# A change to a kernel

A Trainium2 kernel in raw Bass. Each change is traced through the code before it is run; then its result is given, and at the end why.

## The inputs

From the reference program:

~~~python
D_MODEL = 1024
BATCH = 1
SEQ = 256
DEPTH = 2
CHUNK = 64
N_MIXERS = 2
NORM_EPS = 1e-6
ATTN_HEADS = 16
ATTN_KV_HEADS = 4
ATTN_HEAD_DIM = 64
ATTN_GROUP = ATTN_HEADS // ATTN_KV_HEADS
ATTN_WINDOW = 128
WINDOW_CHUNKS = ATTN_WINDOW // CHUNK
ROPE_THETA = 10000.0
ATTN_IN_DIM = (ATTN_HEADS + 2 * ATTN_KV_HEADS) * ATTN_HEAD_DIM
HGRN_HEADS = 8
HGRN_KEY_DIM = D_MODEL // HGRN_HEADS
HGRN_VAL_DIM = D_MODEL // HGRN_HEADS
HGRN_IN_DIM = 4 * D_MODEL
PEER_HEADS = 8
PEER_N_KEYS = 128
PEER_N_EXPERTS = PEER_N_KEYS * PEER_N_KEYS
PEER_TOPK = 16
PEER_QUERY_DIM = 256
PEER_HALF = PEER_QUERY_DIM // 2
PEER_BLOCK = 128
N_ATTN_LAYERS = (DEPTH + N_MIXERS - 1) // N_MIXERS
N_HGRN_LAYERS = DEPTH // N_MIXERS
kernel_name = "hybrid_swa_hgrn2_peer_trunk"
_drawn_inputs = setup_inputs
def setup_inputs(seed: int = 0) -> dict:
    key = jax.random.key(seed)
    ks = jax.random.split(key, 16)
    f32 = jnp.float32
    nrm = lambda k, shape, scale: jax.random.normal(k, shape, f32) * scale
    return {
        'x': nrm(ks[0], (BATCH, SEQ, D_MODEL), 1.0),
        'mixer_norm': 1.0 + nrm(ks[1], (DEPTH, D_MODEL), 0.01),
        'attn_w_in': nrm(ks[2], (N_ATTN_LAYERS, D_MODEL, ATTN_IN_DIM), D_MODEL ** -0.5),
        'attn_sinks': nrm(ks[3], (N_ATTN_LAYERS, ATTN_HEADS), 0.5),
        'attn_w_out': nrm(ks[4], (N_ATTN_LAYERS, ATTN_HEADS * ATTN_HEAD_DIM, D_MODEL), (ATTN_HEADS * ATTN_HEAD_DIM) ** -0.5),
        'hgrn_w_in': nrm(ks[5], (N_HGRN_LAYERS, D_MODEL, HGRN_IN_DIM), D_MODEL ** -0.5),
        'hgrn_lb_raw': nrm(ks[6], (N_HGRN_LAYERS, HGRN_HEADS * HGRN_KEY_DIM), 0.5),
        'hgrn_out_norm': 1.0 + nrm(ks[7], (N_HGRN_LAYERS, HGRN_VAL_DIM), 0.01),
        'hgrn_w_out': nrm(ks[8], (N_HGRN_LAYERS, D_MODEL, D_MODEL), D_MODEL ** -0.5),
        'ffn_norm': 1.0 + nrm(ks[9], (DEPTH, D_MODEL), 0.01),
        'peer_w_q': nrm(ks[10], (DEPTH, D_MODEL, PEER_HEADS * PEER_QUERY_DIM), D_MODEL ** -0.5),
        'peer_sub_keys': nrm(ks[11], (DEPTH, PEER_HEADS, 2, PEER_N_KEYS, PEER_HALF), PEER_HALF ** -0.5),
        'peer_u': nrm(ks[12], (DEPTH, PEER_N_EXPERTS, D_MODEL), D_MODEL ** -0.5),
        'peer_v': nrm(ks[13], (DEPTH, PEER_N_EXPERTS, D_MODEL), D_MODEL ** -0.5),
        'final_norm': 1.0 + nrm(ks[14], (D_MODEL,), 0.01),
    }
def setup_inputs(seed=0):
    import zlib
    import numpy as np
    out = dict(_drawn_inputs(seed))
    spreads = {}
    factors = {'mixer_norm': 6.552,
     'attn_sinks': 8.0,
     'hgrn_out_norm': 42.442,
     'ffn_norm': 25.16,
     'peer_sub_keys': 2.669,
     'peer_u': 2.932,
     'final_norm': 33.047}
    for name, (base, spread) in spreads.items():
        noise = np.random.default_rng([zlib.crc32(name.encode()), seed]).standard_normal(out[name].shape)
        drawn = base * np.exp(spread * noise) if base else spread * noise
        out[name] = __import__('jax').numpy.asarray(drawn.astype(out[name].dtype))
    for name, factor in factors.items():
        out[name] = (out[name] * factor).astype(out[name].dtype)
    return out
~~~

## The kernel

This version passes the check below. Parts that the changes do not touch are left out, as marked.

~~~python
from contextlib import ExitStack
import numpy as np
import concourse.bass as bass
from concourse import mybir
F32 = mybir.dt.float32
U32 = mybir.dt.uint32
U8 = mybir.dt.uint8
ALU = mybir.AluOpType
ACT = mybir.ActivationFunctionType
AX = mybir.AxisListType.X
P = 128
TILES = 2
D = 1024
KT = D // P
EPS = 1e-6
HALF = 512
ITERS = 4
GQ, HD = 4, 64
QK = (GQ + 1) * HD
AW = (GQ + 2) * HD
AIN = KT * AW
# ... lines 22 to 25 left out
PH, KEYS, TOPK = 8, 128, 16
# ... lines 27 to 30 left out
RHC = RH * 2
RING = 8
# ... lines 33 to 59 left out
THIRD = (Pair(spread((20, 31)), 31, 32, spread((33, 38)) + (39, 42, 44, 46, 47), 43),
         Pair(spread((24, 30)), 30, 31, spread((32, 36)) + (37,) + spread((39, 43)) + (54,), 44),
         Pair(spread((11, 26)), 26, 27, tuple(range(28, 47, 2)), 41))
FOURTH = (Pair(spread((50, 66)), 66, 67, (68,) + spread((70, 73), (75, 80)) + (88,), 85),
# ... lines 64 to 70 stand in the diff
        self.engine, self.done, self.n = engine, done, 0
    def restart(self):
        self.engine.sem_clear(self.done)
        self.n = 0
# ... lines 75 to 82 left out
def bands(ap, n):
    return ap.rearrange("p (n w) -> p n w", n=n)
# ... lines 85 to 118 left out
def trunk(nc, x, cos, sin, masks_attn, masks_hgrn, ident_in, place_in, gains, mixer_gain, sinks, lb_raw, out_gain,
          attn_in, attn_out, hgrn_in, hgrn_out, route_w, experts, out):
    with ExitStack() as ctx:
# ... lines 122 to 125 left out
        def sem(name):
            return ctx.enter_context(nc.semaphore(name))
        ring = sb("ring", [P, RING * 2 * D])
        wmix = sb("wmix", [P, UNIT_HOMES + 1, 2 * D])
        wroute = sb("wroute", [P, ITERS, (KT + 1) * RHC * P])
        h = sb("h", [P, TILES, D])
        xn = sb("xn", [P, TILES, D])
        xTs = sb("xTs", [P, 2, KT, P])
# ... lines 134 to 147 left out
        ss = sb("ss", [P, 1])
# ... lines 149 to 152 left out
        rstd = sb("rstd", [P, 1])
        warm = sb("warm", [P, 2])
        rroute = sb("rroute", [P, TILES])
# ... lines 156 to 167 left out
        picks = sb("picks", [P, RHC, TOPK * TOPK])
        zeros = picks[:].rearrange("p c w -> p (c w)")
        grids = picks[:].bitcast(U32)
        cand, crest = picks[:, 0:RH, 0:PAIRS], picks[:, RH:RHC, 0:PAIRS]
# ... lines 172 to 182 left out
        def cut(room):
            at = [0]
            def part(words):
                at[0] += words
                assert at[0] <= room.shape[-1]
                return room[:, at[0] - words:at[0]]
            return part
        mix = sb("mix", [P, 3336])
        part = cut(mix)
        qkT_a = part(3 * P)
        vA = bands(part(ITERS * HD), ITERS)
        kA = bands(part(ITERS * CHUNK), ITERS)
        mx, mxs, nm, sink_d, sink_e, den, den_s, rden = (bands(part(2 * GQ), 2) for _ in range(8))
        cos_t, sin_t = bands(part(TILES * HD), TILES), bands(part(TILES * HD), TILES)
        amask = part(128 + 192)
        stash = bands(part(ITERS * AW), ITERS)
        part = cut(mix)
        hkq = part(4 * P)
        hk, hq = hkq[:, 0:2 * P], hkq[:, 2 * P:4 * P]
        sufpre = part(4 * P)
        suf, pre = sufpre[:, 0:2 * P], sufpre[:, 2 * P:4 * P]
        kq = bands(part(2 * 4 * P), 2)
        scT = part(2 * P)
        state = bands(part(ITERS * 2 * P), ITERS)
        hss = part(2)
# ... lines 208 to 221 stand in the diff
        pT = xTs[:, 0].rearrange("p k t -> p (k t)")
        prob = xn[:, 1].rearrange("p (g s) -> p g s", g=GQ)
        a_oT_slots, a_on_slots = prob[:, 0:2, CHUNK:CHUNK + P], prob[:, 2:4, CHUNK:CHUNK + P]
# ... lines 225 to 233 left out
        def a_oT(n):
            return a_oT_head if n < ITERS else a_oT_slots
        def in_fours(tile, k):
            return bands(xn[:, tile], HH)[:, :, k * P:(k + 1) * P]
# ... lines 238 to 253 left out
        acc = ps("acc", [P, D])
        y = ps("y", [P, D])
# ... lines 256 to 258 left out
        x0_in, x1_in, ident_sem = sem("x0_in"), sem("x1_in"), sem("ident_sem")
        rope_in, early_in, late_in = sem("rope_in"), sem("early_in"), sem("late_in")
        gain_in, gainT_in, gain_ready, gain_kept = sem("gain_in"), sem("gainT_in"), sem("gain_ready"), sem("gain_kept")
        wattn0_in = [sem(f"wattn0_in{g}") for g in range(ITERS)]
        wattn0_rest = sem("wattn0_rest")
        wout0_in = [sem(f"wout0_in{g}") for g in range(ITERS)]
        whgrn_in = [sem(f"whgrn_in{k}") for k in range(UNIT_PLACES)]
        whgrn_out_in = sem("whgrn_out_in")
        wroute_in = [sem(f"wroute_in{k}") for k in range(ITERS)]
        slot_in = [sem(f"slot_in{k}") for k in range(RING)]
# ... lines 269 to 275 stand in the diff
        half_rows, half_square, half_out = sem("half_rows"), sem("half_square"), sem("half_out")
        dots_ready, diag_ready, slots_free = sem("dots_ready"), sem("diag_ready"), sem("slots_free")
# ... lines 278 to 284 stand in the diff
        a_o, a_on_ready, a_oT_ps, a_oT_ready = sem("a_o"), sem("a_on_ready"), sem("a_oT_ps"), sem("a_oT_ready")
        a_outproj = sem("a_outproj")
        h_proj, h_act, h_gs, h_odd = sem("h_proj"), sem("h_act"), sem("h_gs"), sem("h_odd")
        h_factors, h_score = sem("h_factors"), sem("h_score")
        h_decayed, h_decayedT_ps, h_decayedT = sem("h_decayed"), sem("h_decayedT_ps"), sem("h_decayedT")
        h_o, h_sq, h_ims, h_rstd = sem("h_o"), sem("h_sq"), sem("h_ims"), sem("h_rstd")
        h_on_ready, h_oT_ps, h_oT_ready = sem("h_on_ready"), sem("h_oT_ps"), sem("h_oT_ready")
        h_outproj, unit_moved = sem("h_outproj"), sem("unit_moved")
        r_proj, r_qT, r_score, r_top = sem("r_proj"), sem("r_qT"), sem("r_score"), sem("r_top")
        r_done, r_gate, g_shift, g_exp = sem("r_done"), sem("r_gate"), sem("g_shift"), sem("g_exp")
        ROPE = ((cos_t, cos), (sin_t, sin))
        EARLY = ((amask, masks_attn), (sink_t[:], sinks.to_broadcast([P, 4 * GQ])))
# ... lines 297 to 303 stand in the diff
            if place < UNIT_HOMES:
                return wmix[:, place]
            if place == MOVED_PLACE:
                return wroute[:, 1, 0:2 * D]
# ... lines 308 to 316 stand in the diff
            return ring[:, k * 2 * D + D:(k + 1) * 2 * D]
        def own_tile(p):
            return p % 2
        def norm_at(p, tail):
            return 2 * p + 2 + tail
        def evacuations(p):
            return 2 * p + 1
        def banks0(g):
            return (ab[:, 0], ab[:, 1], cbank[:]) if g % 2 == 0 else (acc[:, 0:HALF], acc[:, HALF:D], rbank[:])
        def ahead_bank(g):
            return (acc[:, 0:HALF], acc[:, HALF:D], rbank[:], cbank[:])[g]
# ... lines 328 to 347 left out
        def _(sp):
            def load_unit(x):
                place, (j, half) = UNIT_PLACE[x], unit_part(x)
                tile, i = x // 16, x // 4 % ITERS
                if x < UNIT_HOMES:
                    sp.wait_ge(a_outproj, ITERS + 1 + x)
                elif place < UNIT_HOMES:
                    sp.wait_ge(h_proj, last_use_of_place(x) + 1)
                elif place == MOVED_PLACE:
                    sp.wait_ge(r_score, CHUNKS + 4)
                else:
                    sp.wait_ge(r_score, CHUNKS + (6 if place < UNIT_HOMES + 2 else 5))
                sp.dma_start(unit_weights(place), hgrn_in[heads_at(tile, i) * 2 + j][:, half * 2 * D:(half + 1) * 2 * D]).then_inc(whgrn_in[place], 16)
            def load_hgrn_out(tile, i):
                n = tile * ITERS + i
                if n > 0:
                    sp.wait_ge(h_outproj, n)
                else:
                    sp.wait_ge(a_outproj, 2 * ITERS)
                sp.dma_start(bands(wmix[:, UNIT_HOMES], HH), hgrn_out[heads_at(tile, i)]).then_inc(whgrn_out_in, 16)
            def load_route(layer, pair):
                if layer and pair == 0:
                    sp.wait_ge(r_score, CHUNKS + 3)
                elif layer and pair == 1:
# ... lines 372 to 381 stand in the diff
                for i in range(ITERS):
                    r = q - HEAD - HGRN_PERIOD * i
                    if r == 37 and i < ITERS - 1:
                        load_hgrn_out(tile, i + 1)
            sp.dma_start(h[:, 0], x[0]).then_inc(x0_in, 16)
            for to, of in ROPE:
                sp.dma_start(to, of).then_inc(rope_in, 16)
            half = AIN // 2
            sp.dma_start(win0(0)[:, 0:half], attn_in[0][:, 0:half]).then_inc(wattn0_in[0], 16)
            sp.dma_start(win0(0)[:, half:AIN], attn_in[0][:, half:AIN]).then_inc(wattn0_rest, 16)
            sp.wait_ge(x0_in, 16)
            sp.dma_start(win0(1), attn_in[1]).then_inc(wattn0_in[1], 16)
            sp.wait_ge(wattn0_rest, 16)
            sp.dma_start(win0(2), attn_in[2]).then_inc(wattn0_in[2], 16)
            sp.wait_ge(wattn0_in[1], 16)
            sp.dma_start(win0(3), attn_in[3]).then_inc(wattn0_in[3], 16)
            sp.dma_start(h[:, 1], x[1]).then_inc(x1_in, 16)
            sp.wait_ge(wattn0_in[2], 16)
            for g in range(ITERS):
# ... lines 401 to 415 stand in the diff
                    elif p == 2 and q == 15:
                        load_route(1, 3)
                    elif p == 2 and q == 36:
                        load_route(1, 2)
# ... lines 420 to 426 left out
                    if p == 3 and q == 5:
                        sp.wait_ge(norm_done, norm_at(3, 0) + 1)
                        sp.dma_start(out[0], xn[:, 0]).then_inc(out_done, 16)
            sp.wait_ge(norm_done, norm_at(3, 1) + 1)
            sp.dma_start(out[1][:, HALF:D], xn[:, 1, HALF:D]).then_inc(out_done, 16)
            sp.wait_ge(out_done, 16 * (TILES + 1))
        @block.gpsimd
        def _(pool):
# ... lines 435 to 437 left out
            pool.wait_ge(xT_ps, 4)
            pool.memset(prob[:, :, 0:CHUNK], 0.0).then_inc(cleared, 1)
            for n in range(PHASES * PER):
                q, k = n % PER, slot_of(n)
                if n == 0:
                    pool.wait_ge(first_eight_done, 1)
                elif n == TOPK // 2:
# ... lines 445 to 452 stand in the diff
                    pool.wait_ge(slots_free, tensor_rows(n - RING) + 1)
                late = n - PHASES * PER + 2
                if late < 0:
                    pool.indirect_dma_start(
                        out=ring[:, k * 2 * D:(k + 1) * 2 * D], out_offset=None, in_=experts,
# ... lines 458 to 468 left out
                ).then_inc(late_v[j], 16)
        @block.scalar
        def _(act):
# ... lines 472 to 479 stand in the diff
            def warm_table(k):
                act.wait_ge(warm_ready, 1)
                act.activation(warm[:, 1:2], warm[:, 0:1], ACT.Sqrt)
            def exps(n, w, source, to):
                g2 = n % 2
                act.wait_ge(a_nm, n + 1)
                for g in range(GQ):
                    act.activation(to(g), source(g), ACT.Exp, bias=nm[:, g2, g:g + 1], accum_out=den[:, g2, g:g + 1])
                act.activation(sink_e[:, g2], sink_d[:, g2], ACT.Exp).then_inc(a_exp, 1)
            def v0(g):
                act.wait_ge(a_proj, g + 1)
                copy(vA[:, g], banks0(g)[0][:, QK:AW]).then_inc(a_v, 1)
# ... lines 492 to 495 left out
            def exp0(g):
                side = sm[:, g % 2 * HALF:(g % 2 + 1) * HALF]
                exps(g, P, lambda c: bands(side, GQ)[:, c], lambda c: bands(side, GQ)[:, c])
            def pT0(g):
                act.wait_ge(a_pT_ps, g + 1)
                copy(pT_head[:, g % 2 * HALF:(g % 2 + 1) * HALF], banks0(g)[1]).then_inc(a_pT_act, 1)
            def oT0(g):
# ... lines 503 to 509 stand in the diff
                if r == 13:
                    act.wait_ge(a_qkT_ps, n + 1)
                    copy(qkT(n), ab[:, 1, 0:3 * P]).then_inc(a_qkT, 1)
# ... lines 513 to 520 left out
                elif r == 32:
                    act.wait_ge(a_oT_ps, n + 1)
                    copy(a_oT(n), bands(ab[:, 0, 256:512], 2)).then_inc(a_oT_ready, 1)
            def hgrn(tile, i, r):
                n = tile * ITERS + i
                if r == 14:
# ... lines 527 to 529 left out
                    act.activation(bands(xn[:, tile], HH)[:, :, 0:2 * P], ab[:, :, 0:2 * P], ACT.Tanh, scale=0.5)
# ... lines 531 to 537 left out
                elif r == 25 and tile == 0:
                    act.wait_ge(h_decayedT_ps, i + 1)
                    copy(k_decayedT(tile), bands(cbank[:, 0:2 * P], HH)).then_inc(h_decayedT, 1)
                elif r == 27:
                    act.wait_ge(h_o, n + 1)
                    for j in range(HH):
                        last = act.activation(h_on(tile)[:, j], cbank[:, 256 + j * P:256 + (j + 1) * P], ACT.Square, scale=0.5,
                                              accum_out=hss[:, j:j + 1])
# ... lines 546 to 551 left out
                elif r == 32:
                    act.wait_ge(h_oT_ps, n + 1)
                    copy(h_oT(tile), bands(cbank[:, 0:2 * P], HH), scale=ogain4[:]).then_inc(h_oT_ready, 1)
            def route_copy(u, c):
# ... lines 556 to 558 left out
                elif u % UNITS == 1:
                    copy(rqT[:, 2:4], bands(ab[:, 0], RHC)[:, 2:4]).then_inc(r_qT, 1)
                else:
                    copy(rqT[:], bands(rbank[:], RHC)).then_inc(r_qT, 1)
            def route_exp(u):
                hs, tile = heads_of(u), own_tile(u // UNITS)
                act.wait_ge(g_shift, u + 1)
                act.activation(ge[:, hs], cvs[:, hs], ACT.Exp, scale=rroute[:, tile:tile + 1]).then_inc(g_exp, 1)
# ... lines 567 to 582 left out
            def beside(p, q):
                tile = 1 - own_tile(p)
                if q == 2 and p:
                    act.wait_ge(h_ready, evacuations(p))
                    norm_squares(norm_at(p, 0), tile)
                elif q == 3 and p:
                    norm_sqrt(norm_at(p, 0), rstd[:])
                elif q == 6 and p == 3:
                    act.wait_ge(norm_done, norm_at(3, 0) + 1)
# ... lines 592 to 598 stand in the diff
                elif p == 0 and q == FIRST_HEAD_ONE[3] + 2:
                    route_exp(1)
                elif q == 85 and p == 0:
# ... lines 602 to 615 left out
                if p == 1 and FIRST_MOVE <= q < FIRST_MOVE + MOVES:
                    s = slice((q - FIRST_MOVE) * 2 * D // MOVES, (q - FIRST_MOVE + 1) * 2 * D // MOVES)
# ... lines 618 to 620 left out
                if q == MIXED + 2:
                    act.wait_ge(h_ready, evacuations(p) + 1)
                    norm_squares(norm_at(p, 1), tile)
                elif q == MIXED + 5:
                    norm_sqrt(norm_at(p, 1), rroute[:, tile:tile + 1])
# ... lines 626 to 637 left out
            for to, of in EARLY:
                act.dma_start(to, of).then_inc(early_in, 16)
            warm_table(0)
            act.wait_ge(x0_in, 16)
            norm_squares(0, 0)
            norm_sqrt(0, rstd[:])
# ... lines 644 to 661 left out
            pT0(3)
            act.wait_ge(x1_in, 16)
            norm_squares(1, 1)
# ... lines 665 to 671 stand in the diff
            stash_qkv(0)
            route_exp(0)
            stash_qkv(1)
# ... lines 675 to 681 left out
            act.activation(mix[:, 0:HALF], acc[:, 0:HALF], ACT.Square, accum_out=ss2[:, 0:1]).then_inc(half_square, 1)
            act.wait_ge(slots_free, tensor_rows(PHASES * PER))
            act.activation(mix[:, HALF:D], acc[:, HALF:D], ACT.Square, accum_out=ss2[:, 1:2]).then_inc(ss_ready, 1)
            norm_sqrt(norm_at(3, 1), rstd[:])
            act.wait_ge(rstd_ready, norm_at(3, 1) + 1)
            act.wait_ge(half_out, 1)
            link(copy(xn[:, 1, 0:HALF], xn[:, 1, 0:HALF], scale=rstd[:]))
            act.dma_start(out[1][:, 0:HALF], xn[:, 1, 0:HALF]).then_inc(out_done, 16)
        @block.vector
        def _(dve):
            link = InOrder(dve, dve_done)
            def norm_ims(k):
                dve.wait_ge(ss_ready, k + 1)
                link(dve.tensor_scalar(ms[:], ss[:], 1.0 / D, EPS, ALU.mult, ALU.add))
                dve.reciprocal(ims[:], ms[:]).then_inc(ims_ready, 1)
            def norm_scale(k, tile, by, sent):
# ... lines 698 to 703 stand in the diff
            def gained(k, side, row, half, source):
                dve.wait_ge(xT_ps, 2 * k + half + 1)
                ks = slice(4 * half, 4 * half + 4)
                dve.tensor_tensor(xTs[:, side, ks], source.rearrange("p (k t) -> p k t", k=4),
                                  gainT[:, row, ks].unsqueeze(2).broadcast_to([P, 4, P]), ALU.mult).then_inc(xT_mix if row < 2 else xT_route, 1)
            def add_up(tile, bank):
                dve.tensor_tensor(h[:, tile], h[:, tile], bank, ALU.add).then_inc(h_ready, 1)
            def rotate(n, tile, bank):
# ... lines 712 to 718 stand in the diff
                heads = [P, GQ + 1, HD // 2]
                c, sn = cos_t[:, tile].unsqueeze(1), sin_t[:, tile].unsqueeze(1)
                dve.tensor_tensor(bands(rot_c, GQ + 1), qk, c.broadcast_to([P, GQ + 1, HD]), ALU.mult)
                dve.tensor_tensor(bands(rot_s, GQ + 1)[:, :, 0:32], qk[:, :, 32:64], sn[:, :, 0:32].broadcast_to(heads), ALU.mult)
                link.mark(dve.tensor_tensor(bands(rot_s, GQ + 1)[:, :, 32:64], qk[:, :, 0:32], sn[:, :, 32:64].broadcast_to(heads), ALU.mult))
            def rotated(n):
                to, (rot_c, rot_s) = rqk(n), rot(n)
                link.hold()
                dve.tensor_tensor(to[:, 0:QK], rot_c, rot_s, ALU.add)
                dve.tensor_tensor(to[:, QK:QK + HD], rot_c[:, QK - HD:QK], rot_s[:, QK - HD:QK], ALU.add).then_inc(a_rope, 1)
            def shifts(n, i, source):
                g2 = n % 2
                sink = sink_t[:, i * GQ:(i + 1) * GQ]
# ... lines 732 to 734 left out
                dve.tensor_scalar(nm[:, g2], mxs[:, g2], -1.0, None, ALU.mult).then_inc(a_nm, 1)
# ... lines 736 to 740 left out
            def weigh(n, bank):
                dve.wait_ge(a_o, n + 1)
                dve.tensor_tensor(a_on(n).rearrange("p c (h d) -> p c h d", h=2), bank[:, 0:GQ * HD].rearrange("p (c h d) -> p c h d", c=2, h=2),
                                  rden[:, n % 2].rearrange("p (c h) -> p c h", c=2).unsqueeze(3).broadcast_to([P, 2, 2, HD]),
                                  ALU.mult).then_inc(a_on_ready, 1)
# ... lines 746 to 748 left out
            def mask0(g):
                dve.wait_ge(a_score, g + 1)
                side = bands(sm[:, g % 2 * HALF:(g % 2 + 1) * HALF], GQ)
                for half in range(2):
                    last = dve.scalar_tensor_tensor(side[:, half:GQ:2], bands(banks0(g)[2 - half][:, 0:2 * P], 2), HD ** -0.5,
                                                    amask[:, 0:128].unsqueeze(1).broadcast_to([P, 2, P]), ALU.mult, ALU.add)
                link(last)
                shifts(g, g, side)
            def attention(i, r):
# ... lines 758 to 763 left out
                elif r == 17:
                    dve.wait_ge(a_score, n + 1)
                    for half, bank in ((0, ab[:, 1]), (1, cbank[:])):
                        last = dve.scalar_tensor_tensor(
                            prob[:, half:GQ:2, 2 * P - w:2 * P], bands(bank[:, 0:2 * w], 2),
                            HD ** -0.5, amask[:, 128:320].unsqueeze(1).broadcast_to([P, 2, w]), ALU.mult, ALU.add)
# ... lines 770 to 775 left out
                elif r == 25:
                    dve.wait_ge(a_pT_ps, ITERS + 2 * i + 2)
                    dve.tensor_copy(pT[:, HALF:D], cbank[:]).then_inc(a_pT_dve, 1)
# ... lines 779 to 782 left out
            def produce(level):
                to = kq[:, level % 2]
                if level == 1:
                    dve.tensor_tensor(to[:, 2 * P:4 * P], hq, pre, ALU.mult).then_inc(h_factors, 1)
                else:
                    b = 1 << (level - 1)
                    dve.tensor_tensor(needed(to, b), needed(hkq, b), needed(sufpre, b), ALU.mult).then_inc(h_factors, 1)
# ... lines 790 to 803 left out
            def hgrn(tile, i, r):
                n = tile * ITERS + i
                if r == 15:
# ... lines 807 to 809 left out
                    dve.scalar_tensor_tensor(bands(hq, HH), tanh_q(tile), 1.0, ab[:, :, 0:P], ALU.add, ALU.mult).then_inc(h_factors, 1)
# ... lines 811 to 813 left out
                elif r == 16:
                    dve.scalar_tensor_tensor(gg(tile), gg(tile), 1.0, ab[:, :, 3 * P:4 * P], ALU.add, ALU.mult).then_inc(h_gs, 1)
# ... lines 816 to 820 left out
                elif r == 23:
                    link(consume(tile, i, 6))
                    if tile == 0:
                        dve.tensor_tensor(k_decayed(tile), bands(hk, HH), bands(suf, HH), ALU.mult).then_inc(h_decayed, 1)
                    else:
                        dve.tensor_tensor(kq[:, 0, 2 * P:4 * P], hq, pre, ALU.mult).then_inc(h_factors, 1)
# ... lines 827 to 832 left out
                elif r == 30:
# ... lines 834 to 836 left out
                    dve.tensor_tensor(h_on(tile), h_on(tile), gg(tile), ALU.mult).then_inc(h_on_ready, 1)
# ... lines 838 to 920 left out
            def compare(u):
                places(heads_of(u), slice(0, TOPK))
                cs, to, shape = grid_of(u)
                link.mark(dve.tensor_tensor(to, sid[:, cs].unsqueeze(2).broadcast_to(shape),
                                            cab[:, heads_of(u)].rearrange("p h c k -> p (h c) k").unsqueeze(3).broadcast_to(shape), ALU.bitwise_xor))
            def choose(u):
                hs = heads_of(u)
                p, count = u // UNITS, hs.stop - hs.start
                _, to, _ = grid_of(u)
# ... lines 930 to 938 left out
            def gates(u):
# ... lines 940 to 945 left out
                dve.tensor_tensor(gate[:, here].rearrange("p (h k) -> p h k", k=TOPK), ge[:, hs],
                                  ginv[:, hs].unsqueeze(2).broadcast_to([P, count, TOPK]), ALU.mult).then_inc(r_gate, count)
# ... lines 948 to 962 left out
            def later_eight():
# ... lines 964 to 970 left out
                link(dve.scalar_tensor_tensor(expert[:, 0, some], chosen[:, 0, 0, some], float(KEYS), chosen[:, 0, 1, some], ALU.mult, ALU.add))
# ... lines 972 to 986 left out
            def foreground(n):
                tile, k = own_tile(n // PER), slot_of(n)
                dve.wait_ge(slot_in[k], 16 * (n // RING + 1))
                dve.tensor_tensor_reduce(out=u_rows(k), in0=u_rows(k), in1=xn[:, tile], scale=1.0, scalar=0.0,
                                         op0=ALU.mult, op1=ALU.add, accum_out=dots[:, n % TOPK:n % TOPK + 1]).then_inc(dots_ready, 1)
                if n and vector_row(n - 1):
                    add_row(n - 1)
            def add_row(n):
# ... lines 995 to 997 left out
                dve.scalar_tensor_tensor(h[:, tile], v_rows(k), coef[:, c:c + 1], h[:, tile], ALU.mult, ALU.add).then_inc(v_added, 1)
            def beside(p, q):
# ... lines 1000 to 1002 left out
                    if vector_rows(p * PER):
                        dve.wait_ge(v_added, vector_rows(p * PER))
                    add_up(tile, acc[:])
# ... lines 1006 to 1012 stand in the diff
                    gained(norm_at(p, 0), 0, 1, q - 6, ab[:, q - 6])
                if p == 0 and q in FIRST_HEAD_ONE:
                    route_head(1, FIRST_HEAD_ONE.index(q))
                if p == 0 and q == 84:
                    dve.tensor_tensor(lbp[:], lbr[:], lbr[:], ALU.subtract).then_inc(lb_zero, 1)
                elif p == 0 and q == 87:
                    dve.wait_ge(lb_exp, 1)
                    link(dve.reciprocal(lbp[:], lbe[:]))
                    link(dve.tensor_tensor(lbe[:], lbe[:], lbp[:], ALU.mult))
                    link(dve.tensor_tensor(lb[:], lbe[:], lbe[:], ALU.subtract))
                    dve.tensor_scalar(half_lb[:], lb[:], -0.5, 0.5, ALU.mult, ALU.add)
                    dve.tensor_scalar(ogain4[:], ogain[:], 0.25, None, ALU.mult)
                    dve.tensor_scalar(mid_lb[:], lb[:], 0.5, 0.5, ALU.mult, ALU.add).then_inc(lb_ready, 1)
                for unit in range(2, UNITS):
                    if q in pair_plan(p, unit).dve:
                        route_pair(p * UNITS + unit, pair_plan(p, unit).dve.index(q))
# ... lines 1029 to 1035 left out
                if q == MIXED:
                    if p == 0:
                        dve.wait_ge(a_outproj, 2 * ITERS)
# ... lines 1039 to 1043 left out
                        link(dve.memset(scT, 0.0))
                elif q == MIXED + 2:
                    gained(norm_at(p, 1), 1, 2 + (p + 1) // 2, 0, ab[:, 0])
                    gained(norm_at(p, 1), 1, 2 + (p + 1) // 2, 1, ab[:, 1])
# ... lines 1048 to 1054 stand in the diff
            norm_ims(0)
            norm_plain(0, 0)
            dve.wait_ge(gainT_in, 16)
            gained(0, 0, 0, 0, ab[:, 0])
# ... lines 1059 to 1081 left out
            dve.wait_ge(a_outproj, ITERS)
            dve.tensor_tensor(h[:, 0, HALF:D], h[:, 0, HALF:D], y[:, HALF:D], ALU.add).then_inc(h_ready, 1)
# ... lines 1084 to 1086 left out
            gained(1, 0, 0, 0, acc[:, 0:HALF])
            gained(1, 0, 0, 1, acc[:, HALF:D])
            dve.wait_ge(late_in, 16 * len(LATE))
# ... lines 1090 to 1096 stand in the diff
            first_eight(0)
            second_eight(0)
            later_eight()
# ... lines 1100 to 1107 left out
            link(dve.tensor_scalar(ms2[:, 0:1], ss2[:, 0:1], 1.0 / D, EPS, ALU.mult, ALU.add))
            dve.tensor_tensor(xn[:, 1, 0:HALF], acc[:, 0:HALF], mix[:, D:D + HALF], ALU.mult).then_inc(half_out, 1)
            dve.wait_ge(ss_ready, norm_at(3, 1) + 1)
            link(dve.scalar_tensor_tensor(ms2[:, 1:2], ss2[:, 1:2], 1.0 / D, ms2[:, 0:1], ALU.mult, ALU.add))
            dve.reciprocal(ims[:], ms2[:, 1:2]).then_inc(ims_ready, 1)
            dve.wait_ge(rstd_ready, norm_at(3, 1) + 1)
            dve.scalar_tensor_tensor(xn[:, 1, HALF:D], acc[:, HALF:D], rstd[:], mix[:, D + HALF:2 * D], ALU.mult, ALU.mult).then_inc(norm_done, 1)
        @block.tensor
        def _(pe):
            def transposes(of, half, to):
                for c in range(4):
                    at_ = (half * 4 + c) * P
                    last = nc.tensor.transpose(to[:, c * P:(c + 1) * P], of[:, at_:at_ + P], ident[:])
                last.then_inc(xT_ps, 1)
            def project_qkv(to, side, w, ks):
                for k in ks:
                    last = nc.tensor.matmul(to[:, 0:AW], xTs[:, side, k], w[:, k * AW:(k + 1) * AW], start=k == 0, stop=k == KT - 1)
                if ks[-1] == KT - 1:
                    last.then_inc(a_proj, 1)
# ... lines 1127 to 1131 left out
            def project_out(n, c, j, w):
                last = nc.tensor.matmul(y[:, j * HALF:(j + 1) * HALF], a_oT(n)[:, c],
                                        w[:, c * D + j * HALF:c * D + (j + 1) * HALF], start=n % ITERS == 0 and c == 0, stop=True,
                                        skip_group_check=True)
                if c == 1 and j == 1:
                    last.then_inc(a_outproj, 1)
                elif c == 1 and n == ITERS - 1:
                    last.then_inc(y_half, 1)
            def p0(g, part_):
# ... lines 1141 to 1143 left out
                elif part_ == 0:
                    pe.wait_ge(wattn0_in[g], 16)
                    if g >= 2:
# ... lines 1147 to 1160 stand in the diff
                transpose_qk(g, banks0(g)[1])
            def s0(g):
                pe.wait_ge(a_qkT, g + 1)
                if g >= 2:
                    pe.wait_ge(a_oT_ready, g - 1)
                for c in range(GQ):
                    rows = slice(c % 2 * HD, c % 2 * HD + HD)
# ... lines 1168 to 1170 left out
            def pt0(g):
                pe.wait_ge(a_exp, g + 1)
                side = sm[:, g % 2 * HALF:(g % 2 + 1) * HALF]
                for c in range(GQ):
                    last = nc.tensor.transpose(banks0(g)[1][:, c * P:(c + 1) * P], side[:, c * P:(c + 1) * P], ident[:])
                last.then_inc(a_pT_ps, 1)
            def o0(g):
                pe.wait_ge(a_pT_act, g + 1)
                for c in range(GQ):
                    last = nc.tensor.matmul(banks0(g)[2][:, c * HD:(c + 1) * HD], pT_head[:, g % 2 * HALF + c * P:g % 2 * HALF + (c + 1) * P], vA[:, g],
# ... lines 1181 to 1192 left out
            def attention(i, r):
# ... lines 1194 to 1197 left out
                elif r in (15, 16):
                    pe.wait_ge(a_qkT, n + 1)
                    if i == 0:
                        pe.wait_ge(a_stash, ITERS)
                    for g in range(2 * (r - 15), 2 * (r - 15) + 2):
                        bank = (ab[:, 1], cbank)[g % 2]
                        rows = slice(g % 2 * HD, g % 2 * HD + HD)
# ... lines 1205 to 1210 left out
                elif r in (22, 23):
                    pe.wait_ge(a_exp, n + 1)
                    bank = (ab[:, 1], cbank)[r - 22]
                    for g in range(2 * (r - 22), 2 * (r - 22) + 2):
                        for b in range(2):
                            to = (g % 2 * 2 + b) * P
                            last = nc.tensor.transpose(bank[:, to:to + P], prob[:, g, b * P:(b + 1) * P], ident[:])
                    last.then_inc(a_pT_ps, 1)
                elif r in (27, 28):
                    pe.wait_ge(a_pT_act, n + 1)
                    pe.wait_ge(a_pT_dve, i + 1)
                    for g in range(2 * (r - 27), 2 * (r - 27) + 2):
                        to = ab[:, 0, g * HD:(g + 1) * HD]
# ... lines 1224 to 1233 left out
            def project(n, r):
# ... lines 1235 to 1240 left out
                for u in range(2):
# ... lines 1242 to 1245 left out
                    for c in range(3):
                        for k in range(KT // 2):
                            step, cost = cost * 7 // 32, cost + 1 + c // 2
# ... lines 1249 to 1273 left out
            def hgrn(tile, i, r):
# ... lines 1275 to 1284 left out
                elif r == 26:
# ... lines 1286 to 1292 left out
                    for j in range(HH):
                        own = slice(j * P, (j + 1) * P)
                        to = cbank[:, 256 + j * P:256 + (j + 1) * P]
# ... lines 1296 to 1319 left out
            def broadcast_gain(row):
                for k in range(KT):
                    last = nc.tensor.matmul(y[:, k * P:(k + 1) * P], ident[0:HD, row * KT + k:row * KT + k + 1].broadcast_to([HD, P]),
                                            gain_rows[:], start=True, stop=True, skip_group_check=True)
                last.then_inc(gain_ready, 1)
            def route_project(u, c, ks):
                if ks[0] == 0 and opens_chunk(u, c):
                    route_begin(u, c)
                for k in ks:
                    last = nc.tensor.matmul(bank_of(u, c), weights_of(u)[:, (k * RHC + c) * P:(k * RHC + c + 1) * P], xTs[:, 1, k],
                                            start=k == 0, stop=k == KT - 1)
                if ks[-1] == KT - 1 and closes_chunk(u, c):
                    last.then_inc(r_proj, 1)
            def route_begin(u, c):
# ... lines 1334 to 1340 left out
                elif unit >= 2:
                    pe.wait_ge(wroute_in[pair_of(u)], 16 * (p // 2 + 1))
                    pe.wait_ge(r_top, chunk_of(u, 0))
                    if u == 2:
                        pe.wait_ge(a_stash, 3)
            def route_scores(u, cs):
                pe.wait_ge(r_qT, chunk_of(u, cs[0]) + 1)
                for c in cs:
                    last = nc.tensor.matmul(bank_of(u, c), rqT[:, c], weights_of(u)[:, (KT * RHC + c) * P:(KT * RHC + c + 1) * P], start=True, stop=True)
                last.then_inc(r_score, 1)
            def pair_projects(p, unit, q):
                slots = pair_plan(p, unit).pe
                if q in slots:
                    s, n = slots.index(q), len(slots)
                    first, end = s * RHC * KT // n, (s + 1) * RHC * KT // n
                    for c in range(first // KT, (end - 1) // KT + 1):
                        route_project(p * UNITS + unit, c, range(max(first - c * KT, 0), min(end - c * KT, KT)))
            def foreground(n):
# ... lines 1359 to 1362 left out
                if n == 0:
                    pe.wait_ge(a_stash, 2)
# ... lines 1365 to 1379 left out
            def beside(p, q):
                tile = 1 - own_tile(p)
                if p == 0 and q in (1, 2):
# ... lines 1383 to 1391 stand in the diff
                    if q in (5, 6):
                        transposes(xn[:, tile], q - 5, ab[:, q - 5])
                    elif q == HEAD:
# ... lines 1395 to 1400 left out
                if p == 3:
                    if q == 2:
                        broadcast_gain(2)
                    return
                for i in range(ITERS):
                    if p == 0:
                        attention(i, q - ATTN_HEAD - ATTN_PERIOD * i)
                    else:
# ... lines 1409 to 1414 stand in the diff
                    transposes(h[:, tile], 0, ab[:, 0])
                    transposes(h[:, tile], 1, ab[:, 1])
                elif q == MIXED + 3:
                    route_project(u, 0, range(KT))
                elif q == MIXED + 4:
                    route_project(u, 1, range(KT))
# ... lines 1421 to 1424 left out
                elif q in (MIXED + 7, MIXED + 8):
                    route_project(u + 1, q - MIXED - 5, range(KT))
# ... lines 1427 to 1434 left out
            pe.wait_ge(norm_done, 1)
            transposes(xn[:, 0], 0, ab[:, 0])
            transposes(xn[:, 0], 1, ab[:, 1])
# ... lines 1438 to 1469 left out
            pe.wait_ge(norm_done, 2)
            transposes(xn[:, 1], 0, acc[:, 0:HALF])
            transposes(xn[:, 1], 1, acc[:, HALF:D])
# ... lines 1473 to 1477 left out
            for half in range(2):
                pe.wait_ge(xT_route, half + 1)
                for c in range(2):
# ... lines 1481 to 1490 stand in the diff
                        foreground(p * PER + q - 1)
                    beside(p, q)
            foreground(PHASES * PER - 1)
def shape_constants():
    pos = np.arange(TILES * P, dtype=np.float32)[:, None]
    freq = np.float32(10000.0) ** (-np.arange(0, HD, 2, dtype=np.float32) / np.float32(HD))
    angle = (pos * freq[None]).astype(np.float32)
    c, s = np.cos(angle), np.sin(angle)
    cos = np.concatenate([c, c], 1).reshape(TILES, P, HD).transpose(1, 0, 2)
    sin = np.concatenate([-s, s], 1).reshape(TILES, P, HD).transpose(1, 0, 2)
# ... lines 1501 to 1515 left out
def lay_out(a):
# ... lines 1517 to 1522 left out
    attn_out = a["attn_w_out"][0].reshape(4, 2, P, D).transpose(0, 2, 1, 3).reshape(4, P, 2 * D)
    w = a["hgrn_w_in"][0].reshape(KT, P, 4, 8, P)
    hgrn_in = w.transpose(3, 1, 0, 2, 4).reshape(8, P, KT * HALF)
    hgrn_out = a["hgrn_w_out"][0].reshape(4, HH, P, D).transpose(0, 2, 1, 3)
    wq = a["peer_w_q"].reshape(2, KT, P, ITERS, RHC, P).transpose(0, 3, 2, 1, 4, 5).reshape(2 * ITERS, P, -1)
    keys = a["peer_sub_keys"].reshape(2, ITERS, RHC, KEYS, P).transpose(0, 1, 4, 2, 3).reshape(2 * ITERS, P, -1)
    return {
        "x": a["x"].reshape(TILES, P, D),
        "mixer_gain": np.concatenate([a["mixer_norm"], a["ffn_norm"]]).reshape(4, KT, P).transpose(2, 0, 1),
        "gains": np.concatenate([a["ffn_norm"].reshape(-1, P), a["final_norm"].reshape(-1, P), np.zeros((HD - 3 * KT, P), np.float32)]),
# ... lines 1533 to 1535 left out
        "experts": np.concatenate([a["peer_u"], a["peer_v"]], 2).reshape(2 * EXPERTS, 2 * D),
    }
_ORDER = ["x", "cos", "sin", "masks_attn", "masks_hgrn", "ident_in", "place_in", "gains", "mixer_gain", "sinks", "lb_raw", "out_gain",
          "attn_in", "attn_out", "hgrn_in", "hgrn_out", "route_w", "experts"]
def kernel(**inputs):
# ... lines 1541 to 1546 left out
    args.append(nc.dram_tensor("out", (TILES, P, D), F32, kind="ExternalOutput").ap())
    trunk(nc, *args)
    r = run_bass_kernel_spmd(nc, [arrays], core_ids=[0])
    return r.results[0]["out"].reshape(1, TILES * P, D)
~~~

## The check

Each version is built for the chip and then run in the instruction-level simulator with its race detector on. The run must end, and the outputs must be finite and agree with the reference within bounds. A version can fail by a data race, a semaphore race, a deadlock, NaN or inf, wrong values, a read of memory that it has not written, or a refusal by the build. The simulator fills memory that was never written with NaN and refuses most reads of bytes that still belong to an earlier tile. The race detector takes semaphore waits and drains, with what follows from them, as order. Queue order serves between TensorE's matmuls and transposes, except in the row-tile case below; on another engine it does not order a compute instruction's write after an earlier compute instruction's read, whatever the distance. It also counts as data races, when nothing orders them, two engines on one PSUM bank and 32-partition quadrant, reads included; two matmuls from different row tiles of one tiling mode into one bank and quadrant; and two Pool instructions in which different Q7 cores both read or both write the same 16 partitions, the cores being counted from each operand's start partition. A wait on an engine's compute instruction covers its earlier compute instructions. Most reads of SBUF or PSUM bytes last written under another tensor's name are refused, padding included.

## Change 1, to the kernel above

~~~diff
--- before.py
+++ after.py
@@ -64,7 +64,9 @@
           Pair(spread((45, 57)), 57, 58, spread((59, 63)) + (74, 75, 77) + spread((79, 82)), 78),
           Pair(spread((36, 52)), 52, 53, tuple(range(54, 73, 2)), 67))
 FIRST_HEAD_ONE = spread((3, 9)) + (10,)
-LAST_AHEAD = (3, 4, 5, 6)
+LAST_STASH = 1
+AHEAD_PIECES = ((0, 6), (6, 11), (11, 16), (16, 22), (22, 27), (27, 32))
+GROUP_AHEAD = (2, 3, 5, 6)
 HEAD_DVE = {0: tuple(range(111, 118)), 1: (118, 119, 120, 122, 123, 125, 126)}
 class InOrder:
     def __init__(self, engine, done):
@@ -208,14 +210,14 @@
         hms = part(2)
         him = part(2)
         hrs = part(2)
-        part = cut(wroute[:, ITERS - 1])
+        part = cut(ring[:, ITERS * AIN:RING * 2 * D])
         sm = part(2 * HALF)
         rot_head = part(2 * QK)
         rqk_head = bands(part(2 * 3 * P), 2)
         pT_head = part(2 * HALF)
         a_on_head = bands(part(GQ * HD), 2)
-        a_oT_head = bands(part(GQ * HD), 2)
         qkT_b = part(3 * P)
+        a_oT_head = bands(picks[:, 0], 2)
         part = cut(xTs[:, 0].rearrange("p k t -> p (k t)"))
         rot_slots = part(2 * QK)
         rqk_slots = part(3 * P)
@@ -269,7 +271,7 @@
         out_done = sem("out_done")
         dve_done, act_done = sem("dve_done"), sem("act_done")
         h_ready, ss_ready, ims_ready, rstd_ready = sem("h_ready"), sem("ss_ready"), sem("ims_ready"), sem("rstd_ready")
-        norm_done = sem("norm_done")
+        norm_done, gain0_in = sem("norm_done"), sem("gain0_in")
         xT_ps, xT_route, xT_mix = sem("xT_ps"), sem("xT_route"), sem("xT_mix")
         lb_zero, lb_exp, lb_ready = sem("lb_zero"), sem("lb_exp"), sem("lb_ready")
         zeros_ready, cleared, warm_ready = sem("zeros_ready"), sem("cleared"), sem("warm_ready")
@@ -278,7 +280,7 @@
         coef_ready, v_added = sem("coef_ready"), sem("v_added")
         y_half, h_half, first_eight_done = sem("y_half"), sem("h_half"), sem("first_eight_done")
         late_v = [sem("late_v0"), sem("late_v1")]
-        a_stash = sem("a_stash")
+        a_stash, a_ahead = sem("a_stash"), sem("a_ahead")
         a_proj, a_v, a_rope, a_qkT_ps, a_qkT = sem("a_proj"), sem("a_v"), sem("a_rope"), sem("a_qkT_ps"), sem("a_qkT")
         a_score, a_nm, a_exp = sem("a_score"), sem("a_nm"), sem("a_exp")
         a_pT_ps, a_pT_act, a_pT_dve = sem("a_pT_ps"), sem("a_pT_act"), sem("a_pT_dve")
@@ -297,7 +299,7 @@
         LATE = ((lbr[:], lb_raw), (place[:].rearrange("p c a -> p (c a)"), place_in.to_broadcast([P, 2 * TOPK])), (hmask[:], masks_hgrn),
                 (ogain[:], out_gain))
         def win0(g):
-            return ring[:, g * AIN:(g + 1) * AIN] if g < ITERS - 1 else wroute[:, 2, 0:AIN]
+            return ring[:, g * AIN:(g + 1) * AIN]
         def wout0(g):
             return wmix[:, g]
         def unit_weights(place):
@@ -308,9 +310,7 @@
             pair, at_ = ITERS - 1 - (place - UNIT_HOMES) // 2, (place - UNIT_HOMES) % 2
             return wroute[:, pair, at_ * 2 * D:(at_ + 1) * 2 * D]
         def slot_of(n):
-            return (n + 5) % RING
-        def ring_groups(k):
-            return (1, 2, 2, 3, 3)[k]
+            return (n + 6) % RING
         def u_rows(k):
             return ring[:, k * 2 * D:k * 2 * D + D]
         def v_rows(k):
@@ -372,10 +372,6 @@
                     sp.wait_ge(unit_moved, MOVES)
                 elif layer:
                     sp.wait_ge(h_proj, 18 if pair == 3 else 22)
-                elif pair == ITERS - 1:
-                    sp.wait_ge(a_outproj, ITERS)
-                elif pair == 2:
-                    sp.wait_ge(a_proj, 2 * ITERS)
                 sp.dma_start(wroute[:, pair], route_w[layer * ITERS + pair]).then_inc(wroute_in[pair], 16)
             def hgrn_loads(p, q):
                 tile = 1 - own_tile(p)
@@ -401,15 +397,16 @@
                 sp.dma_start(wout0(g), attn_out[g]).then_inc(wout0_in[g], 16)
             load_route(0, 0)
             sp.dma_start(gain_rows[:], gains).then_inc(gain_in, 16)
+            sp.wait_ge(ss_ready, 1)
+            sp.dma_start(xn[:, 0], gains[0:KT].rearrange("(o k) t -> o (k t)", o=1).to_broadcast([P, D])).then_inc(gain0_in, 16)
             for to, of in LATE:
                 sp.dma_start(to, of).then_inc(late_in, 16)
             load_route(0, 1)
             load_route(0, 3)
+            load_route(0, 2)
             for p in range(PHASES):
                 for q in range(PER):
-                    if p == 0 and q == LAST_AHEAD[-1] + 1:
-                        load_route(0, 2)
-                    elif p == 1 and q == 4:
+                    if p == 1 and q == 4:
                         load_route(1, 0)
                     elif p == 1 and q == 104:
                         load_route(1, 1)
@@ -445,8 +442,8 @@
                     pool.wait_ge(r_done, 1)
                 elif n % TOPK == 0:
                     pool.wait_ge(r_done, n // TOPK + 1)
-                if n < RING and k < 5:
-                    pool.wait_ge(a_proj, ITERS + ring_groups(k))
+                if n < RING and k < len(AHEAD_PIECES):
+                    pool.wait_ge(a_ahead, k + 1)
                 if n >= RING and vector_row(n - RING):
                     pool.wait_ge(v_added, vector_rows(n - RING) + 1)
                 elif n >= RING:
@@ -472,8 +469,8 @@
             link = InOrder(act, act_done)
             def copy(to, of, scale=1.0):
                 return act.activation(to, of, ACT.Copy, scale=scale)
-            def norm_squares(k, tile):
-                act.activation(xn[:, tile], h[:, tile], ACT.Square, accum_out=ss[:]).then_inc(ss_ready, 1)
+            def norm_squares(k, tile, to=None):
+                act.activation(xn[:, tile] if to is None else to, h[:, tile], ACT.Square, accum_out=ss[:]).then_inc(ss_ready, 1)
             def norm_sqrt(k, to):
                 act.wait_ge(ims_ready, k + 1)
                 act.activation(to, ims[:], ACT.Sqrt).then_inc(rstd_ready, 1)
@@ -503,7 +500,7 @@
                 act.wait_ge(a_oT_ps, g + 1)
                 copy(a_oT(g), bands(banks0(g)[2][:, 256:512], 2)).then_inc(a_oT_ready, 1)
             def stash_qkv(g):
-                act.wait_ge(a_proj, ITERS + g + 1)
+                act.wait_ge(a_ahead, GROUP_AHEAD[g])
                 copy(stash[:, g], ahead_bank(g)[:, 0:AW]).then_inc(a_stash, 1)
             def attention(i, r):
                 n = ITERS + i
@@ -592,7 +589,7 @@
                     copy(mix[:, D:2 * D], y[:]).then_inc(gain_kept, 1)
                 elif p == 0 and q == 0:
                     stash_qkv(2)
-                elif p == 0 and q == LAST_AHEAD[-1] + 1:
+                elif p == 0 and q == LAST_STASH:
                     stash_qkv(3)
                 elif p == 0 and q == 2:
                     route_copy(1, 2)
@@ -665,7 +662,7 @@
             norm_sqrt(1, rstd[:])
             oT0(3)
             act.wait_ge(h_ready, 1)
-            norm_squares(2, 0)
+            norm_squares(2, 0, y[:])
             norm_sqrt(2, rroute[:, 0:1])
             route_copy(0, 0)
             route_copy(0, 1)
@@ -698,6 +695,10 @@
                 dve.wait_ge(gain_ready, sent)
                 dve.wait_ge(rstd_ready, k + 1)
                 dve.scalar_tensor_tensor(xn[:, tile], h[:, tile], by, y[:], ALU.mult, ALU.mult).then_inc(norm_done, 1)
+            def norm_scale_in_place(k, tile, by):
+                dve.wait_ge(gain0_in, 16)
+                dve.wait_ge(rstd_ready, k + 1)
+                dve.scalar_tensor_tensor(xn[:, tile], h[:, tile], by, xn[:, tile], ALU.mult, ALU.mult).then_inc(norm_done, 1)
             def norm_plain(k, tile):
                 dve.wait_ge(rstd_ready, k + 1)
                 dve.tensor_scalar(xn[:, tile], h[:, tile], rstd[:], None, ALU.mult).then_inc(norm_done, 1)
@@ -712,7 +713,7 @@
                 if tile == 0:
                     dve.wait_ge(a_v, n + 1)
                 else:
-                    dve.wait_ge(a_proj, 2 * ITERS)
+                    dve.wait_ge(a_ahead, len(AHEAD_PIECES))
                     dve.wait_ge(a_stash, n - ITERS + 1)
                 rot_c, rot_s = rot(n)
                 qk = bands(bank[:, 0:QK], GQ + 1)
@@ -1006,7 +1007,7 @@
                 elif q == 3 and p:
                     norm_ims(norm_at(p, 0))
                 elif q == 4 and p == 3:
-                    norm_scale(norm_at(p, 0), tile, rstd[:], 5)
+                    norm_scale(norm_at(p, 0), tile, rstd[:], 4)
                 elif q == 4 and p:
                     norm_plain(norm_at(p, 0), tile)
                 elif q in (6, 7) and p in (1, 2):
@@ -1048,7 +1049,7 @@
                 elif q == MIXED + 4:
                     norm_ims(norm_at(p, 1))
                 elif q == MIXED + 5:
-                    norm_scale(norm_at(p, 1), tile, rroute[:, tile:tile + 1], p + 2)
+                    norm_scale(norm_at(p, 1), tile, rroute[:, tile:tile + 1], p + 1)
                 for unit in range(2):
                     if q in HEAD_DVE[unit]:
                         route_head((p + 1) * UNITS + unit, HEAD_DVE[unit].index(q))
@@ -1090,7 +1091,7 @@
             top_half(0)
             link(top_half(1))
             best_eight()
-            norm_scale(2, 0, rroute[:, 0:1], 1)
+            norm_scale_in_place(2, 0, rroute[:, 0:1])
             top_other_half(0)
             top_other_half(1)
             candidates(0)
@@ -1147,14 +1148,16 @@
                         pe.wait_ge(a_v, g - 1)
                         pe.wait_ge(a_rope, g - 1)
                 project_qkv(banks0(g)[0], 0, win0(g), range(part_ * 4, part_ * 4 + 4))
-            def ahead(g, ks):
-                if ks[0] == 0:
-                    if g == 0:
+            def ahead(piece):
+                for step in range(*AHEAD_PIECES[piece]):
+                    g, k = step // KT, step % KT
+                    if step == 0:
                         pe.wait_ge(xT_mix, 4)
                         pe.wait_ge(a_rope, ITERS)
-                    elif g >= 2:
+                    elif g >= 2 and k == 0:
                         pe.wait_ge(r_top, g - 1)
-                project_qkv(ahead_bank(g), 0, win0(g), ks)
+                    last = nc.tensor.matmul(ahead_bank(g)[:, 0:AW], xTs[:, 0, k], win0(g)[:, k * AW:(k + 1) * AW], start=k == 0, stop=k == KT - 1)
+                last.then_inc(a_ahead, 1)
             def t0(g):
                 if g >= 2:
                     pe.wait_ge(a_pT_act, g - 1)
@@ -1383,9 +1386,6 @@
                     route_project(1, q + 1, range(KT))
                 elif p == 0 and q == 3:
                     route_scores(1, (2, 3))
-                if p == 0 and q in LAST_AHEAD:
-                    s, n = LAST_AHEAD.index(q), KT // len(LAST_AHEAD)
-                    ahead(ITERS - 1, range(s * n, (s + 1) * n))
                 if p in (1, 2):
                     if q == 5:
                         pe.wait_ge(norm_done, norm_at(p, 0) + 1)
@@ -1409,6 +1409,8 @@
                         hgrn(tile, i, q - HEAD - HGRN_PERIOD * i)
                 u = (p + 1) * UNITS
                 if q == MIXED + 2:
+                    if p == 0:
+                        pe.wait_ge(gain_in, 16)
                     broadcast_gain((p + 1) // 2)
                 if q == MIXED + 1:
                     pe.wait_ge(h_ready, evacuations(p) + 1)
@@ -1481,10 +1483,8 @@
                     route_project(0, c, range(4 * half, 4 * half + 4))
             route_scores(0, (0,))
             route_scores(0, (1,))
-            pe.wait_ge(gain_in, 16)
-            broadcast_gain(0)
-            for g in range(ITERS - 1):
-                ahead(g, range(KT))
+            for piece in range(len(AHEAD_PIECES)):
+                ahead(piece)
             for p in range(PHASES):
                 for q in range(PER):
                     if p or q:
~~~

### Trace

1. Hunks in order.
- Constants: `AHEAD_PIECES` and `GROUP_AHEAD` appear, and `LAST_STASH` replaces `LAST_AHEAD`.
- Head scratch moves from `wroute[:, 3]` to the end of `ring`, and `a_oT_head` goes to `picks[:, 0]`.
- Semaphores `gain0_in` and `a_ahead` are added.
- `win0(3)` moves into `ring`. `slot_of` becomes `(n + 6) % RING`, and `ring_groups` goes.
- `load_route` loses two waits for layer 0.
- SP gains a gain broadcast DMA into `xn[:, 0]` behind `ss_ready` 1. `load_route(0, 2)` is issued early.
- Pool gates n < 8 on `a_ahead`.
- `norm_squares` takes `to`, and norm 2 uses `y`.
- `stash_qkv` waits on `a_ahead`, and stash 3 moves to q 1.
- `norm_scale_in_place` is new. `rotate` waits `a_ahead` 6.
- The `norm_scale` counts fall by one.
- PE: `ahead(piece)` is rewritten, `broadcast_gain(0)` leaves the head, and the `gain_in` wait moves to `MIXED + 2` of p 0.

2. Does the scratch fit? AIN = 8*384 = 3072, so the room is 16384 - 12288 = 4096 words. The parts are 1024 + 640 + 768 + 1024 + 256 + 384 = 4096, an exact fit, so the assert holds. `picks[:, 0]` has 256 words; `bands(..., 2)` gives [P, 2, 128], the shape of `bands(banks0(g)[2][:, 256:512], 2)`.

3. Do gathers overwrite weights still in use? Slot k covers words 2048k to 2048k+2047. The pieces end at words 2304, 4224, 6144, 8448, 10368 and 12288, each at or past the slot ends 2048, 4096, 6144, 8192, 10240 and 12288. n = 2 takes slot 0 and waits `a_ahead` 1; n = 7 takes slot 5 and waits 6. Matmuls complete in order, so the piece counts cover the readers.

4. n = 0 and 1 take slots 6 and 7, the head scratch. Pool waits `first_eight_done`, raised after DVE passed `dve.wait_ge(a_outproj, ITERS)`. That covers PE's reads of `sm`, `pT_head` and `qkT_b`, and ACT's writes that fed them. `a_on_head` was written by DVE itself and read by PE before the same count. Ordered.

5. `a_oT_head` against `picks`: ACT writes it after `a_oT_ps`, and PE reads it in `project_out`. DVE writes `cand` only after its `a_outproj` wait. The users of `zeros` are left out, so nothing is claimed on them.

6. Removed waits in `load_route`: pair 3 waited for head scratch in `wroute[:, 3]`, and pair 2 for `win0(3)` in `wroute[:, 2]`. Both tenants have moved to `ring`, so layer 0 has no earlier tenant visible there.

7. `GROUP_AHEAD`: group 0 ends at step 8, in piece 1 (ends 11), value 2. Group 1 ends at 16, value 3. Group 2 ends at 24, in piece 4 (22 to 27), value 5. Group 3 ends at 32, value 6. All match. While ACT reads group 0 in `acc[:, 0:HALF]`, PE writes other banks.

8. Norm 2 squares into `y`, which is PSUM, fp32, legal for ACT. ACT has waited `h_ready` 1, so DVE's reads of `y` are over and, through `a_outproj` 4, PE's writes too. PE's next visible writes to `y` come after `route_scores(0, (0,))`, which waits `r_qT` 1 from the later `route_copy(0, 0)`. Closed.

9. `gain_ready` counts: the broadcasts are p 0, 1, 2 at `MIXED + 2` and then p 3 at q 2, giving 1, 2, 3, 4. The waits are p + 1 = 1, 2, 3, and 4. They agree.

10. The new DMA: `sp.wait_ge(ss_ready, 1)`, then `sp.dma_start(xn[:, 0], gains[0:KT]...)`. Which accesses to `xn[:, 0]` precede its use in `norm_scale_in_place`?
- (a) ACT `norm_squares(0, 0)` writes squares there and raises `ss_ready` to 1.
- (b) DVE `norm_plain(0, 0)` writes `xn[:, 0] = h * rstd`, after `rstd_ready` 1, and raises `norm_done`.
- (c) PE waits `norm_done` 1 and runs `transposes(xn[:, 0], 0, ab[:, 0])` and half 1, raising `xT_ps`.

The wait for `ss_ready` 1 covers (a) only. (b) needs `ims_ready` and then `rstd_ready`, both of which come later than that increment.

11. Could SP's earlier waits order (b) and (c)? They are `x0_in`, `wattn0_rest`, `wattn0_in[1]` and `wattn0_in[2]`, all raised by input DMAs that wait on no compute engine. `load_route(0, 0)` has no wait, and the `wout0` loop body is one DMA line. No count from DVE or PE reaches SP before the DMA.

12. Does the queue help? The weight loads issued ahead make the DMA late in practice. But the Trainium skill's DMA page states that nothing orders DMAs across the 16 engines and that the completion semaphore is the ordering available; being behind other DMAs orders nothing against DVE or PE. The only `gain0_in` wait is in `norm_scale_in_place`, after (b) on DVE, and leaves (b) and the DMA unordered with each other.

13. By contrast `ss_ready` 2 comes from `norm_squares(1, 1)`, which follows `pT0(3)` on ACT and hence PE's transposes of norm 0. The value awaited here is 1, so that chain is not used.

14. Remaining place: `norm_scale_in_place` reads and writes `xn[:, 0]` elementwise, after `gain0_in` 16 and `rstd_ready` 3. Its operands are legal. The broadcast shape is [1, 1024] to [P, 1024].

15. Forecast: a data race on `xn[:, 0]`, the SP gain DMA against DVE's `norm_plain(0, 0)` write and PE's first transposes. It is missing order on every schedule, met in the opening part of the run. Were the DMA early enough, values would also be wrong, but the detector comes first. No deadlock or space fault was found.

Verdict before the run: it fails with a data race (chance of passing: 4 in 100).

### Result

The version failed with a data race.

~~~text
RaceCondition: Single-core race (core 0)
WRITE(xn) without proper synchronization with prior op READ(xn) which is PE instruction #5, but this WRITE is only synchronized with PE instructions through #0. The current op is SDMA packets on HWDGE queue of SP (qSPDynamicHW) engines 0,1,2,3,4,5,6,7,8,9,10,11,12,13,14,15 (#15 on engine 0).
Prior Instruction I-9535 :  PE Matmult wait:S[norm_done]>=1 out=[dt.float32@ab_set:[[1024, 128], [1, 128]]] in=[dt.float32@ident_set:[[128, 128], [1, 128]], dt.float32@xn_set:[[2048, 128], [1, 128]]] start_tensor_calc=True stop_tensor_calc=True is_transpose=True tile_size=(128, 128) tile_position=(0, 0) 
Current Instruction I-72 :  SP DMACopy wait:S[ss_ready]>=1 out=[dt.float32@xn_set:[[2048, 128], [1, 1024]]] in=[dt.float32@gains_set:[[0, 128], [1, 1024]]] queue=qSPDynamicHW mode=Copy oob_is_err=True cce_op=AluOpType.bypass single_packet=False ant_dge_precooked=True  update:S[gain0_in]+=16
~~~

## Trying a fix

Step 10 of the trace found this fault: DMA I-72 waits only for `ss_ready` 1, while `norm_plain(0, 0)` writes and PE transposes read `xn[:, 0]` later. The prior op, I-9535, is one of those transposes, behind `norm_done` 1. The repair needs a count raised after both transpose halves: `xT_ps` 2.

~~~diff
--- before.py
+++ after.py
@@ -398,5 +398,5 @@
             load_route(0, 0)
             sp.dma_start(gain_rows[:], gains).then_inc(gain_in, 16)
-            sp.wait_ge(ss_ready, 1)
+            sp.wait_ge(xT_ps, 2)
             sp.dma_start(xn[:, 0], gains[0:KT].rearrange("(o k) t -> o (k t)", o=1).to_broadcast([P, D])).then_inc(gain0_in, 16)
             for to, of in LATE:
~~~

The second `transposes(xn[:, 0], ...)` raises `xT_ps` to 2, and PE had waited for `norm_done` 1, which follows ACT's squares through `ims_ready` and `rstd_ready`. All earlier uses of `xn[:, 0]` are covered. Later `xT_ps` increments follow on PE, so no semaphore race arises. The inputs of that chain are likely all issued before this wait, so a deadlock is improbable. The main risk is a second fault in left-out users of `picks`, `qkT_b` or `y`. Chance of passing: 85 in 100.

The patched version passed the check.

The run confirms the wait on `xT_ps` 2; the patched version was not run on a chip. It cures the fault without order beyond what the tile needs, since both transpose halves must be over. It gives up an early start of the gain DMA and of SP's later loads. By step 13, waiting for `ss_ready` 2 should also order the DMA; that was not run, and the PE calls of `pt0` which it rests on are in left-out lines. The forecast guessed at left-out lines for the inputs. The other hunks passed together; none was tested alone.

## Why change 1 failed

By the race detector's rule, a DMA write over bytes that compute on other engines read or wrote earlier needs a wait that covers those reads and writes. Before the change no DMA wrote this tile here: PE broadcast the gain into `y`.

On a chip the race is real. A gain write that lands early would feed wrong rows to the transposes, and one before `norm_plain` would lose the gain. The loads queued ahead make this rare at most; not run.

The trace in hindsight. The forecast was right; steps 10 and 11 decided it, and they hold. The message reports the PE pair; the DVE pair in step 12 is unordered too. Step 1 says that Pool gates n < 8 on `a_ahead`, which is too wide: the test `k < len(AHEAD_PIECES)` leaves out n = 0 and 1 (slots 6 and 7), as steps 3 and 4 treat them. Step 4 rested on left-out lines for the increment of `first_eight_done`, step 5 for the writes of `cand`, and step 8 for the half of `y` read before `h_ready`. The patched version, which differs only in the wait, shows no checker fault in the ring pieces, the `y` squares, the gain counts or the moved scratch.

To carry over. When a DMA is added into a reused buffer, list every reader and writer of the old contents and check that the waits before the DMA, with what follows from them, cover all of them, here the transposes and not only the squares.
